# A change to a kernel

A Trainium2 kernel in raw Bass. Each change is traced through the code before it is run; then its result is given, and at the end why.

## The inputs

From the reference program:

~~~python
D_MODEL = 2048
BATCH = 1
SEQ = 256
DEPTH = 2
EPS = 1e-6
LRU_HEADS = 12
LRU_HEAD_DIM = 128
LRU_WIDTH = LRU_HEADS * LRU_HEAD_DIM
CONV_WIDTH = 4
LRU_C = 8.0
DIL_PATTERNS = ((128, 1), (512, 4), (2048, 16))
N_DIL = 3
ATT_HEADS_PER_GROUP = 4
ATT_HEAD_DIM = 128
ATT_HEADS = N_DIL * ATT_HEADS_PER_GROUP
ATT_WIDTH = ATT_HEADS * ATT_HEAD_DIM
ATT_OUT = ATT_HEADS_PER_GROUP * ATT_HEAD_DIM
EVEN_SIZES = (LRU_WIDTH, LRU_WIDTH, ATT_WIDTH, ATT_WIDTH, ATT_WIDTH, ATT_OUT)
EVEN_IN = 2 * LRU_WIDTH + 3 * ATT_WIDTH + ATT_OUT
EVEN_OUT = LRU_WIDTH + ATT_OUT
GLA_HEADS = 4
GLA_DK = 128
GLA_DV = 256
GLA_KW = GLA_HEADS * GLA_DK
GLA_VW = GLA_HEADS * GLA_DV
GLA_RANK = 16
GLA_TAU = 16.0
GLA_CHUNK = 64
SG_GROUPS = 4
SG_GROUP_DIM = 256
SG_WIDTH = SG_GROUPS * SG_GROUP_DIM
SG_CHUNK = 128
ODD_SIZES = (GLA_KW, GLA_KW, GLA_VW, GLA_RANK, GLA_VW, SG_WIDTH, SG_WIDTH, SG_WIDTH)
ODD_IN = 2 * GLA_KW + 2 * GLA_VW + GLA_RANK + 3 * SG_WIDTH
ODD_OUT = GLA_VW + SG_WIDTH
def setup_inputs(seed=0):
    out = dict(first_inputs(seed))
    for name, value in second_inputs(seed + 1).items():
        if name != "x":
            out[name + "_2"] = value
    return out
def setup_inputs(seed=0):
    import zlib
    import numpy as np
    out = dict(_drawn_inputs(seed))
    spreads = {}
    factors = {'hgrn_norm_g_2': 8.0, 'gdn_norm_g_2': 8.0, 'nsa_cmp_pos_2': 6.089}
    for name, (base, spread) in spreads.items():
        noise = np.random.default_rng([zlib.crc32(name.encode()), seed]).standard_normal(out[name].shape)
        drawn = base * np.exp(spread * noise) if base else spread * noise
        out[name] = __import__('jax').numpy.asarray(drawn.astype(out[name].dtype))
    for name, factor in factors.items():
        out[name] = (out[name] * factor).astype(out[name].dtype)
    return out
~~~

## The kernel

This version passes the check below. Parts that the changes do not touch are left out, as marked.

~~~python
from contextlib import ExitStack
import numpy as np
import concourse.bass as bass
from concourse import mybir
F32 = mybir.dt.float32
F32R = mybir.dt.float32r
I32 = mybir.dt.int32
ALU = mybir.AluOpType
ACT = mybir.ActivationFunctionType
AX = mybir.AxisListType
MUL, ADD, SUB, MAX, MIN = ALU.mult, ALU.add, ALU.subtract, ALU.max, ALU.min
D = 2048
# ... lines 13 to 22 left out
C_ID = 0
C_ZERO = 128
C_TRI = 256
# ... lines 26 to 34 left out
COL_AT = {}
# ... lines 36 to 71 left out
def bc(ap, shape):
    return ap.to_broadcast(shape)
def inst(ap, i):
# ... lines 75 to 80 stand in the diff
    return ap.rearrange("p (m n) -> p m n", n=2 * h)[:, :, 0:h]
def mixed(a, b, h):
    n = a.shape[1]
    return bass.AP(a.tensor, a.offset, [list(a.ap[0]), [2 * h, n // (2 * h)], [b.offset - a.offset + h, 2], [1, h]])
def packed(ap, h):
    return ap.rearrange("p (m n) -> p m n", n=h)
def skew(n, m):
    for t in range(n + m - 1):
        yield [(s, t - s) for s in reversed(range(m)) if 0 <= t - s < n]
# ... lines 90 to 132 left out
class Memory:
# ... lines 134 to 142 left out
        self.cst = sb("cst", [128, whole(C_N)])
# ... lines 144 to 148 left out
        self.ident = self.cst[:, C_ID:C_ID + 128]
        self.tri = self.cst[:, C_TRI:C_TRI + 128]
# ... lines 151 to 165 left out
    def c(self, name, i=0, n=1):
        at, _ = COL_AT[name]
        return self.col[:, at + i:at + i + n]
    def lev(self, level):
        return self.cst[:, C_LEV + level * 128:C_LEV + (level + 1) * 128]
    def cell(self, n, *key):
# ... lines 172 to 175 left out
        at = self.cells[key]
# ... lines 177 to 201 left out
        self.l2_at = sb("at", [128, 1024])
        self.l2_ac = sb("ac", [128, 512])
        self.l2_hn = sb("hn", [128, 1024])
        self.l2_vn = sb("vn", [128, 1024])
        self.l2_w = sb("ws", [128, 512])
        self.l2_e3 = sb("e3", [128, 1024])[:, :]
        self.l2_e = [self.l2_ee[:, 0, :], self.l2_ee[:, 1, :], self.l2_e3]
        self.l2_fn = self.l2_vt[:, :, :].rearrange("p a n -> p (a n)")
    def layer3(self, own):
        ar = self.sb("l3", [128, 20864], F32, own)[:, :]
        at = [0]
        def take(n):
            o = at[0]
            at[0] += n
            assert at[0] <= 20864, at
            return ar[:, o:o + n]
        self.l3_gn = take(256)
        self.l3_sm = take(128)[:, 0:96].rearrange("p (a n) -> p a n", a=2)
        oall = take(4096)
        self.l3_o = [oall[:, i * 1024:(i + 1) * 1024].rearrange("p (a n) -> p a n", a=2) for i in range(4)]
# ... lines 222 to 233 left out
        zm = take(4096)
        self.l3_z = zm[:, 0:12 * 260].rearrange("p (c n) -> p c n", c=12)
# ... lines 236 to 242 stand in the diff
        self.l3_v = [qfv[g][:, 2048:3072].rearrange("p (a n) -> p a n", a=2) for g in range(2)]
        self.l3_m = zm.rearrange("p (a n) -> p a n", a=2)
        self.l3_ho = self.l3_k.rearrange("p (a n) -> p a n", a=2)
    def ffn(self, own):
        self.f_hh = self.sb("fhh", [128, 24, 256], F32R, own)
        self.f_hl = self.sb("fhl", [128, 24, 256], F32R, own)
        self.f_m = self.sb("fm", [128, 2, D], F32, own)
        self.f_g = self.sb("fg", [128, D], F32, own)[:, :]
# ... lines 251 to 273 left out
class Lane:
# ... lines 275 to 277 left out
        self.used = self.fed = 0
# ... lines 279 to 283 left out
    def wait_ge(self, *event):
        if event not in self.k.value:
            assert not self.k.counted, event
            return
        name, n = self.k.value[event]
        if self.seen.get(name, 0) < n:
            self.seen[name] = n
            self.e.wait_ge(self.k.sem(name), n)
    def up(self, name, *key, frees=()):
        self.last = self.k.add(name, 1, key)
        for b in frees:
            self.k.value["free", b.i, b.n] = self.last
        return self.k.sem(self.last[0]), 1
    def landed(self, name, *key, also=()):
        value = self.k.add(name, 16, key)
        for event in also:
# ... lines 300 to 307 left out
    def bank(self, *key):
        return self.k.banks[key]
# ... lines 310 to 339 left out
    def split(self, i):
        pass
# ... lines 342 to 349 left out
class Sync(Lane):
    def tiles(self, t0, t1):
        m = self.m
        for i, (name, ti, off, w, total) in enumerate(m.pieces):
            t = m.tile_of[i]
            if off or not t0 <= t < t1:
                continue
            if t >= NRAW:
                self.wait_ge("lo", m.last_piece[t - NRAW])
            src = m.a[name] if ti is None else m.a[name][ti]
            self.e.dma_start(m.raw[t % NRAW][:, 0:total], src).then_inc(*self.landed(f"raw{t % NRAW}", t))
# ... lines 361 to 379 left out
        for i, (tt, n0, n1) in enumerate(((0, 0, 2), (0, 2, 4), (1, 0, 2), (1, 2, 3), (1, 3, 4))):
# ... lines 381 to 384 left out
class Pool(Lane):
# ... lines 386 to 390 left out
    def load(self, name, out, in_, *events):
        for event in events:
            self.wait_ge(*event)
        self.e.dma_start(out, in_).then_inc(*self.landed("l_" + name))
    def headnorm(self, nh, tag):
        for tt in range(2):
            self.rsqrt(nh, tag, tt)
# ... lines 398 to 406 left out
    def layer2(self):
# ... lines 408 to 413 left out
        self.headnorm(4, "gla")
        for tt in range(2):
            self.rsqrt(4, "gate", tt)
        self.load("fn", m.l2_fn, a["final_norm"], ("acc", "od_out", 0, 3), ("turn_lo", "l2_u", 6))
        self.rsqrt(2, "fin")
# ... lines 419 to 425 stand in the diff
            else:
                self.wait_ge("gd_lm", H, level - 1)
            self.e.tensor_tensor(heads(m.l3_dt[:, 0:512]), heads(m.l3_mx[:, 512:1024]),
                                 bc(m.lev(level).unsqueeze(1), [128, 4, 128]), MUL).then_inc(*self.up("gd_mask", H, level))
    def layer3(self):
        m, a = self.m, self.m.a
        self.wait_all("l2")
        self.load("gn", m.l3_gn, a["gn3"])
        self.rsqrt(2, "x2")
        self.inverse_masks(0)
        self.headnorm(4, "gd0")
# ... lines 437 to 471 left out
class Scalar(Lane):
    def split(self, i):
        m = self.m
        name, ti, off, w, total = m.pieces[i]
        t = m.tile_of[i]
        if i:
            self.wait_ge(f"raw{t % NRAW}", t)
        if i == 0:
            self.wait_ge("raw_first")
        if i >= NSPLIT:
            self.wait_ge("used", i - NSPLIT)
            self.wait_ge("lo", i - NSPLIT)
        self.e.activation(m.hi[i % NSPLIT][:, 0:w], m.raw[t % NRAW][:, off:off + w], ACT.Copy).then_inc(*self.up("hi", i))
# ... lines 485 to 503 left out
        for tt in range(2):
# ... lines 505 to 564 left out
    def boundary(self, tag, part, nbs, src, root, norm=None, name=None):
# ... lines 566 to 585 left out
    def turn(self, tag, c0, nch, read):
        m, e = self.m, self.e
        for c in range(0, nch, 2):
# ... lines 589 to 591 left out
            e.activation(m.xhi[:, c0 + c:c0 + c + 2, :], halves(b.t), ACT.Copy).then_inc(*self.up("turn_hi", tag, c))
            yield
    def to_lhs(self, tag, src, c, n, *events):
        m = self.m
        for event in events:
            self.wait_ge(*event)
        self.e.activation(m.xhi[:, c:c + n, :], src, ACT.Copy).then_inc(*self.up("lhs_hi", tag, c))
    def evict(self, out, tag, nb, q, scale=None, func=ACT.Copy):
        self.wait_ge("acc", tag, nb)
        b = self.bank("acc", tag, nb, q)
        src = halves(b.t) if len(out.shape) == 3 else b.t
        kw = {} if scale is None else {"scale": scale}
        self.e.activation(out, src, func, **kw).then_inc(*self.up("evicted", tag, nb, q, frees=[b]))
    def out_part(self, tag, part, ks, dst=None, last=False, first=True, norm=None, held=False):
        m, e = self.m, self.e
        for nb in range(2 if held else 4):
            self.proj(len(ks))
            ns = slice(nb * 512, (nb + 1) * 512)
            for tt in range(2):
                xs = (m.x if dst is None else dst)[:, tt, ns]
                if dst is not None and first:
                    self.wait_ge("acc", tag, part, nb)
                    b = self.bank("acc", tag, part, nb, tt)
                    e.activation(xs, b.t, ACT.Copy).then_inc(*self.up("evicted", tag, nb, tt, frees=[b]))
                if last:
                    self.square(norm, tt, nb, xs, "out", tag, part, nb, tt)
    def headnorm(self, tag, o, nh, dv, sq, *events):
        n = nh * dv
        for tt in range(2):
            for event in events:
                self.wait_ge(*event)
            out = sq[tt] if isinstance(sq, list) else sq[:, tt * n:(tt + 1) * n]
            self.e.activation(out, o[:, tt, :], ACT.Square).then_inc(*self.up("hn_sq", tag, tt))
            yield
# ... lines 626 to 667 stand in the diff
        m, e = self.m, self.e
        gain = lambda c: m.c("ev_norm", c)
        for i in range(2):
            self.split(i)
# ... lines 672 to 684 left out
        e.activation(s1, s1, ACT.Exp, scale=-1.0).then_inc(*self.up("lam_exp"))
        self.wait_ge("lam_exp")
        e.activation(s1, s1, ACT.Ln, bias=1.0).then_inc(*self.up("lam_ln"))
# ... lines 688 to 723 left out
        R, I, TH = m.l1_r, m.l1_i, m.l1_xa
        c8 = m.cell(12, "lam_c8")
        for now in skew(12, 3):
# ... lines 727 to 821 left out
    def tokens(self, tag, dst, last=False):
# ... lines 823 to 831 left out
    def gla_attention(self):
        m, e = self.m, self.e
        o, Ac = m.l2_ee, m.l2_ac
# ... lines 835 to 847 left out
        for tt in range(2):
# ... lines 849 to 861 left out
        e.activation(ab, ab, ACT.Exp, scale=-1.0).then_inc(*self.up("gla_exp"))
        self.wait_ge("gla_exp")
        e.activation(ab, ab, ACT.Ln, bias=1.0).then_inc(*self.up("gla_ln"))
# ... lines 865 to 872 left out
        for tt in range(2):
# ... lines 874 to 878 left out
        for tt in range(2):
            self.wait_ge("evicted", "l2_vd", 1, 1)
            e.activation(m.l2_vd[:, tt, :], m.l2_vd[:, tt, :], ACT.Gelu_apprx_tanh).then_inc(*self.up("l2_gelu_v", tt))
        for tt in range(2):
# ... lines 883 to 895 left out
        for tt in range(2):
            self.wait_ge("evicted", "l2_u", 1, 1)
            e.activation(m.l2_u[:, tt, :], m.l2_u[:, tt, :], ACT.Gelu_apprx_tanh).then_inc(*self.up("l2_gelu_u", tt))
        for tt in range(2):
# ... lines 900 to 902 left out
        for tt in range(2):
# ... lines 904 to 906 left out
    def layer3(self):
        m, e = self.m, self.e
        e1 = m.cell(8, "lb_e")
# ... lines 910 to 956 left out
    def block_tokens(self, dst, tag, nb, z=None):
# ... lines 958 to 961 left out
        for tt in range(2):
# ... lines 963 to 983 left out
    def gdn(self, H):
# ... lines 985 to 1012 left out
        for hh in range(0, 4, 2):
# ... lines 1014 to 1021 left out
        for now in skew(4, 3):
# ... lines 1023 to 1038 left out
        for now in skew(4, 3):
# ... lines 1040 to 1043 left out
        for now in skew(8, 2):
            yield
        yield
        for g in range(2):
            self.wait_ge("gd_tT", H, g)
            b = self.bank("gd_tT", H, g)
            e.activation(Tm[:, g * 512:(g + 1) * 512], b.t, ACT.Copy).then_inc(*self.up("gd_tm", H, 0, g, frees=[b]))
        for level in range(1, 7):
# ... lines 1052 to 1057 left out
            e.activation(DT[:, 512:1024].rearrange("p (m c n) -> p m c n", c=2, n=w), mixed(Tm[:, 512:1024], Tt[:, 0:512], w),
                         ACT.Copy).then_inc(*self.up("gd_mix", H, level))
            self.wait_ge("gd_lm", H, level)
            b = self.bank("gd_lm", H, level)
            e.activation(U[:, 0:512], b.t, ACT.Copy).then_inc(*self.up("gd_mx", H, level, frees=[b]))
# ... lines 1063 to 1066 left out
        e.activation(U[:, 0:512], b.t, ACT.Copy).then_inc(*self.up("gd_u", H, 0, frees=[b]))
# ... lines 1068 to 1071 left out
        e.activation(U[:, 512:1024], b.t, ACT.Copy).then_inc(*self.up("gd_u", H, 1, frees=[b]))
        self.f.add("mid")
        yield
        for tt in range(2):
            self.wait_ge("gd_o", H, tt)
            b = self.bank("gd_o", H, tt)
            e.activation(m.l3_vb[:, tt, :], b.t, ACT.Copy).then_inc(*self.up("gd_out", H, tt, frees=[b]))
        yield from self.headnorm(f"gd{H}", m.l3_vb, 4, 128, DT, ("gd_out", H, 1))
# ... lines 1080 to 1098 stand in the diff
    def layer4(self):
        m, e = self.m, self.e
        for tag, dst in (("l4_vs", m.l4_vs), ("l4_vw", m.l4_vw)):
# ... lines 1102 to 1114 left out
        self.wait_ge("scaled", "l4_small", 0, 0)
# ... lines 1116 to 1119 left out
        e.activation(m.l4_gl[:, :, :], b.t[:, 0:128].rearrange("p (a n) -> p a n", a=2)[:, :, 0:48], ACT.Copy).then_inc(
# ... lines 1121 to 1135 left out
    def heads(self, n):
        while ("o", 8 * n + 7) not in self.f:
            self.step()
        for k in range(4 * n, 4 * n + 4, 2):
            self.to_lhs("l4", self.m.l4_q[:, k:k + 2, :], k, 2, ("acc", "l4_q", 3), ("l4_o", 2 * (k + 1) + 1))
    def compress(self):
        m, e = self.m, self.e
        for which in range(2):
# ... lines 1144 to 1196 left out
        for tt in range(2):
# ... lines 1198 to 1252 left out
class Vector(Lane):
    def split(self, i):
        m = self.m
        name, ti, off, w, total = m.pieces[i]
        t = m.tile_of[i]
        self.wait_ge("hi", i)
        self.e.tensor_tensor(m.lo[i % NSPLIT][:, 0:w], m.raw[t % NRAW][:, off:off + w],
                             m.hi[i % NSPLIT][:, 0:w].bitcast(F32), SUB).then_inc(*self.up("lo", i))
# ... lines 1261 to 1283 left out
        for tt in range(2):
# ... lines 1285 to 1391 left out
    def boundary(self, tag, part, nbs, src, root, gpost, loaded, out, norm=None, name=None):
# ... lines 1393 to 1430 left out
        for nb, tt in ((2, 1), (3, 0), (3, 1)):
# ... lines 1432 to 1447 left out
        self.e.tensor_tensor(out, b.t[0:n, 0:256], self.m.rb[0:n, :], MUL).then_inc(*self.up("scaled", tag, 0, 0, frees=[b]))
# ... lines 1449 to 1462 left out
    def add(self, dst, tag, part, nb, tt, event="acc"):
# ... lines 1464 to 1467 left out
    def out_part(self, tag, part, ks, dst=None, last=False, first=True, norm=None, gpost=None, loaded=None, held=False):
# ... lines 1469 to 1489 left out
    def headnorm(self, tag, o, nh, dv, gb, gate, sq, *events):
        m, e = self.m, self.e
        n = nh * dv
        for tt in range(2):
            s = sq[tt] if isinstance(sq, list) else sq[:, tt * n:(tt + 1) * n]
            self.wait_ge("hn_sq", tag, tt)
            e.tensor_reduce(m.cell(nh, "sum", tag, tt), s.rearrange("p (h e) -> p h e", h=nh), AX.X, ADD).then_inc(
                *self.up("sum", tag, tt))
            self.mean_root(nh, 1.0 / dv, tag, tt)
            yield
        for tt in range(2):
            r = m.cell(nh, "rs", tag, tt)
            oo = o[:, tt, :].rearrange("p (h e) -> p h e", h=nh)
            self.wait_ge("rstd", tag, tt)
            e.tensor_tensor(oo, oo, bc(r.unsqueeze(2), [128, nh, dv]), MUL).then_inc(*self.up("hn", tag, tt, 0))
            if tag == "gla":
                yield
            self.wait_ge("hn", tag, tt, 0)
            for event in events:
                self.wait_ge(*event)
            g = gb if gb.shape[1] == n else bc(gb.unsqueeze(1), [128, nh, dv])
            w = o[:, tt, :] if gb.shape[1] == n else oo
            e.tensor_tensor(w, w, g, MUL).then_inc(*self.up("hn", tag, tt, 1))
            yield
            self.wait_ge("hn", tag, tt, 1)
            e.tensor_tensor(o[:, tt, :], o[:, tt, :], gate[:, tt, :], MUL).then_inc(*self.up("hn", tag, tt, 2))
            yield
    def gated_norm(self, tag, o, gb, n, sq):
        m, e = self.m, self.e
        gate = m.l3_o[n]
        self.wait_ge("evicted", "l3_g", n, 1)
        self.wait_ge("l_gn")
        for tt in range(2):
            g4 = gate[:, tt, :].rearrange("p (h e) -> p h e", h=4)
            e.tensor_tensor(g4, g4, bc(gb.unsqueeze(1), [128, 4, 128]), MUL).then_inc(*self.up("hn", tag, tt))
        for tt in range(2):
            self.wait_ge("hn_sq", tag, tt)
            e.tensor_reduce(m.cell(4, "sum", tag, tt), sq[:, tt * 512:(tt + 1) * 512].rearrange("p (h e) -> p h e", h=4),
                            AX.X, ADD).then_inc(*self.up("sum", tag, tt))
            self.mean_root(4, 1.0 / 128, tag, tt)
            yield
        for tt in range(2):
            r = m.cell(4, "rs", tag, tt)
            self.wait_ge("rstd", tag, tt)
            self.wait_ge("hn", tag, tt)
            for h in range(4):
                hs = slice(h * 128, (h + 1) * 128)
                t = e.scalar_tensor_tensor(out=gate[:, tt, hs], in0=o[:, tt, hs], scalar=r[:, h:h + 1], in1=gate[:, tt, hs],
                                           op0=MUL, op1=MUL)
# ... lines 1539 to 1587 stand in the diff
        gain = lambda c: m.c("ev_norm", c)
        for i in range(2):
            self.split(i)
# ... lines 1591 to 1609 left out
        e.scalar_tensor_tensor(out=s1, in0=lam, scalar=-1.0, in1=lam, op0=MUL, op1=MAX).then_inc(*self.up("lam", "abs"))
        e.tensor_scalar(s2, lam, -1.0, 0.0, MUL, MAX).then_inc(*self.up("lam", "neg"))
        self.wait_ge("lam", "neg")
        self.wait_ge("lam_ln")
        e.tensor_tensor(s2, s1, s2, ADD).then_inc(*self.up("lam", "sum"))
# ... lines 1615 to 1623 left out
        for tag, dst, scale in (("l1_q", m.l1_r, SQ), ("l1_k", m.l1_i, None)):
# ... lines 1625 to 1653 left out
        R, I, TH, xa, xc, ga = m.l1_r, m.l1_i, m.l1_xa, m.l1_xa, m.l1_xc, m.l1_ga
        for now in skew(12, 3):
# ... lines 1656 to 1747 left out
        for tag, dst, scale in (("l2_q", m.l2_q, SQ), ("l2_k", m.l2_k, None)):
# ... lines 1749 to 1774 left out
    def gla_attention(self):
        m, e = self.m, self.e
        b, At, q, k = m.l2_b[:, :], m.l2_at[:, :], m.l2_q[:, :], m.l2_k[:, :]
# ... lines 1778 to 1784 left out
        B = pairs(b, 64)
        ref = bc(B[:, :, 63:64], [128, 8, 64])
# ... lines 1787 to 1800 left out
        for n in range(2):
            for g in range(2):
# ... lines 1803 to 1809 left out
                ts = slice(64 * n, 128)
# ... lines 1811 to 1830 left out
        b, at = m.l2_b, m.l2_at
# ... lines 1832 to 1864 left out
        for tt in range(2):
# ... lines 1866 to 1875 left out
        for tt in range(2):
# ... lines 1877 to 1898 left out
        for tt in range(2):
# ... lines 1900 to 1913 left out
    def layer3(self):
        m, e = self.m, self.e
        lgt = m.c("lb", 0, 8)
        e1, e2, lb, oml = (m.cell(8, "lb_" + n) for n in ("e", "r", "b", "o"))
        e.tensor_tensor(e1, lgt, lgt, SUB).then_inc(*self.up("lb", 0))
# ... lines 1919 to 1921 left out
        e.tensor_tensor(e1, e1, e2, MUL).then_inc(*self.up("lb", 2))
        self.wait_ge("lb", 2)
        e.tensor_tensor(lb, e1, e1, SUB).then_inc(*self.up("lb", 3))
        self.wait_ge("lb", 3)
        e.tensor_scalar(oml, lb, -1.0, 1.0, MUL, ADD).then_inc(*self.up("lb", 4))
# ... lines 1927 to 2003 left out
    def start_inverse(self, H, tt):
        m, e = self.m, self.e
        L4 = m.l3_lt.rearrange("p (h b t) -> p h b t", h=4, b=3)
        T = m.l3_tt[:, tt * 512:(tt + 1) * 512].rearrange("p (h t) -> p h t", h=4)
# ... lines 2008 to 2012 left out
    def gdn(self, H):
# ... lines 2014 to 2016 left out
        hd = H * 4
# ... lines 2018 to 2034 left out
        for hh in range(0, 4, 2):
# ... lines 2036 to 2053 left out
        for now in skew(4, 3):
# ... lines 2055 to 2062 left out
        for now in skew(4, 3):
# ... lines 2064 to 2092 left out
        for now in skew(8, 2):
# ... lines 2094 to 2112 left out
        for level in range(1, 7):
# ... lines 2114 to 2121 left out
            if level < 6:
                T, P = mixed(Tm[:, a], Tt[:, b], w), two(bk.t)
            else:
                T, P = later(Tt[:, b], w), later(bk.t, w)
            e.tensor_tensor(T, T, P, SUB).then_inc(*self.up("gd_tn", H, level, frees=[bk]))
            bk = self.bank("gd_new", H, level)
            self.wait_ge("gd_new", H, level)
            if level < 6:
                T, P = mixed(Tm[:, b], Tt[:, a], w), two(bk.t)
            else:
                T, P = later(Tt[:, a], w), later(bk.t, w)
            e.tensor_tensor(T, T, P, SUB).then_inc(*self.up("gd_tt", H, level, frees=[bk]))
        yield
        yield
        bk = self.bank("gd_lu", H)
        self.wait_ge("gd_lu", H)
        e.tensor_tensor(vb[:, 1, :], vb[:, 1, :], bk.t, SUB).then_inc(*self.up("gd_v1", H, frees=[bk]))
        yield
        self.f.add("mid")
        yield
        yield from self.gated_norm(f"gd{H}", vb, m.l3_gn[:, 128:256], 2 + H, DT)
# ... lines 2143 to 2178 stand in the diff
    def layer4(self):
        m, e = self.m, self.e
        self.proj(4)
        for i, (tag, dst) in enumerate((("l4_kc", m.l4_kc), ("l4_vc", m.l4_vc), ("l4_ks", m.l4_ks), ("l4_kw", m.l4_kw))):
# ... lines 2183 to 2218 left out
        for which, src, tag in ((0, m.l4_kc, "l4_kc"), (1, m.l4_vc, "l4_vc")):
# ... lines 2220 to 2233 left out
    def attention4(self):
        m, e = self.m, self.e
        dm = m.l4_dm
        for t in range(32 * 2 + 5):
            if t >= 6 and t % 2 == 0 and (t - 6) // 2 < 32:
                self.f.add(("o", (t - 6) // 2))
            if t >= 1 and t % 2 == 1 and (t - 1) // 2 < 32:
# ... lines 2241 to 2244 left out
                b0, b1 = self.bank("l4_scores", it, 0), self.bank("l4_scores", it, 1)
# ... lines 2246 to 2285 left out
    def turned(self, tag, i, nb):
        m = self.m
        yield
        for tt in range(2):
            hs = m.f_hh[:, 4 * i:4 * i + 4, tt * 128:(tt + 1) * 128]
# ... lines 2291 to 2337 left out
class Tensor(Lane):
# ... lines 2339 to 2342 left out
    def take(self, ring, *key):
        i = self.turns[ring] % 4 + (0 if ring == "acc" else 4)
        self.turns[ring] += 1
        b = Bank(i, self.uses[i], self.m.banks[i])
        self.uses[i] += 1
        self.k.banks[key] = b
        if b.n:
            self.wait_ge("free", i, b.n - 1)
        return b
    def mm(self, out, l, r, start=True, stop=True):
        return self.e.matmul(out, l, r, start=start, stop=stop, skip_group_check=True)
# ... lines 2354 to 2366 left out
        self.mm(b[tt].t, a, wh, start=first, stop=False)
        self.mm(b[tt].t, a, wl, start=False, stop=False)
        return self.mm(b[tt].t, c, wh, start=False, stop=last)
    def two_tiles(self, name, tiles, ready, lhs=None, turn=None):
# ... lines 2371 to 2373 left out
        for tt in range(2):
# ... lines 2375 to 2397 left out
    def project(self, tag, name, tiles, mode, ready=None, lhs=None, ks=None, head=None, tail=0):
# ... lines 2399 to 2406 left out
        for i in range(2 if head else 0, n - tail):
            ti = tiles[i]
            for hf in range(2):
                p, h, l = self.expect(name, ti, hf * HALF)
                for j in range(2):
# ... lines 2412 to 2414 left out
                    first, last = (i, hf, j) == (0, 0, 0), (i, hf, j) == (n - 1, 1, 1)
# ... lines 2416 to 2525 left out
    def turn(self, tag, src, nch, *event):
        m = self.m
        for c in range(0, nch, 2):
            b = self.take("ps", "turn", tag, c)
            self.wait_ge(*event)
# ... lines 2531 to 2536 left out
    def small_first(self, n, event, *source):
        m = self.m
        b = self.take("ps", event)
        self.wait_ge(*source)
        for tt in range(2):
            t = self.e.transpose(b.t[:, tt * 64:tt * 64 + n], m.sq[0:n, tt * 128:(tt + 1) * 128], m.ident[0:n, 0:n])
        t.then_inc(*self.up(event))
    def out_part(self, tag, part, name, ks, ready, held=False):
        for nb in range(4):
            if held and nb > 1:
                continue
            self.project((tag, part, nb), name, [nb * 4 + k for k in ks], "A", ready, ks=ks)
        if held:
# ... lines 2550 to 2599 stand in the diff
        for i in range(2):
            self.x_turn("x0", i, "x_in")
# ... lines 2602 to 2604 left out
        for nb in range(3):
            block("l1_xa", nb, nb, "B")
        self.bg(self.lru(), R1[0])
        for nb in range(3):
            block("l1_ga", nb, 3 + nb, "B")
# ... lines 2610 to 2630 left out
        for now in skew(12, 3):
# ... lines 2632 to 2648 left out
    def attention1(self):
        m = self.m
        for t in range(8 * 2 + 5):
            if t >= 5 and t % 2 == 1 and (t - 5) // 2 < 8:
# ... lines 2653 to 2658 left out
                for g in range(3):
                    for x in range(kt):
                        i = g * kt + x
                        hd = g * 4 + j
# ... lines 2663 to 2712 left out
    def gla_attention(self):
        m = self.m
        At, Ac, v = m.l2_at, m.l2_ac, m.l2_vt
# ... lines 2716 to 2730 left out
        for tt in range(2):
            for g in range(0, 4, 2):
                bk = self.take("ps", "da_o", "gla", tt, g)
                for i in range(2):
                    hd = g + i
# ... lines 2736 to 2769 left out
        for tt in range(2):
# ... lines 2771 to 2832 left out
    def gdn(self, H):
# ... lines 2834 to 2836 left out
        hs = lambda h: slice(h * 128, (h + 1) * 128)
        hd = H * 4
# ... lines 2839 to 2845 left out
        for hh in range(0, 4, 2):
# ... lines 2847 to 2862 left out
        for now in skew(4, 3):
# ... lines 2864 to 2869 left out
        for now in skew(4, 3):
# ... lines 2871 to 2883 left out
        for now in skew(8, 2):
# ... lines 2885 to 2931 left out
        bk = self.take("ps", "gd_u0", H)
# ... lines 2933 to 2937 left out
        bk = self.take("ps", "gd_lu", H)
# ... lines 2939 to 2943 left out
        bk = self.take("ps", "gd_u1", H)
# ... lines 2945 to 2949 left out
        for tt in range(2):
            bk = self.take("ps", "gd_o", H, tt)
            self.wait_ge("gd_u", H, 1)
            for h in range(4):
                d = h * 384
                if tt == 0:
                    t = self.mm(bk.t[:, hs(h)], AT[:, d:d + 128], Mx[:, hs(h)], start=h == 0)
                else:
                    self.mm(bk.t[:, hs(h)], AT[:, d + 128:d + 256], Mx[:, hs(h)], start=h == 0, stop=False)
                    t = self.mm(bk.t[:, hs(h)], AT[:, d + 256:d + 384], Mx[:, 512 + h * 128:640 + h * 128], start=False)
# ... lines 2960 to 2962 left out
        for i in range(6):
            yield
# ... lines 2965 to 2974 stand in the diff
        self.ends(f"hg{g}")
        if g:
            yield from self.turn("l3_o1", m.l3_o[1], 4, "l3_o", 1, 1)
    def layer4(self):
# ... lines 2979 to 2983 left out
        for tag, i in (("l4_kc", 4), ("l4_vc", 5), ("l4_ks", 6), ("l4_kw", 8)):
            block(tag, 0, i, "B")
# ... lines 2986 to 3009 left out
        for which in range(2):
# ... lines 3011 to 3035 left out
    def attention4(self):
        m = self.m
        for t in range(32 * 2 + 5):
# ... lines 3039 to 3054 left out
            if t >= 4 and t % 2 == 0 and (t - 4) // 2 < 32:
                it = (t - 4) // 2
                s = m.l4_s[it % 3]
                b0, b1 = (self.take("ps", "l4_pT", it, i) for i in range(2))
# ... lines 3059 to 3062 left out
            if t % 2 == 0 and t // 2 < 32:
# ... lines 3064 to 3069 left out
                b0, b1 = (self.take("ps", "l4_scores", it, i) for i in range(2))
# ... lines 3071 to 3079 left out
        for tt in range(2):
# ... lines 3081 to 3087 left out
    def ffn(self, layer):
# ... lines 3089 to 3092 left out
        for half, blocks in enumerate((range(0, 6), range(6, 11))):
# ... lines 3094 to 3099 left out
            for nb in range(4):
                at = nb * 11 + half * 6
# ... lines 3102 to 3114 left out
def schedule():
    out = []
    def tiles(name, r):
        for t in r:
            out.extend([(name, t, 0, HALF, TILE), (name, t, HALF, HALF, TILE)])
# ... lines 3120 to 3169 left out
def arrange(i):
    def tiles(w, cols=None):
        k, n = w.shape
        return np.ascontiguousarray(w.reshape(k // 512, 4, 128, n // 512, 512).transpose(3, 0, 2, 1, 4)
                                    .reshape(-1, 128, TILE))
# ... lines 3175 to 3239 left out
~~~

## The check

Each version is built for the chip and then run in the instruction-level simulator with its race detector on. The run must end, and the outputs must be finite and agree with the reference within bounds. A version can fail by a data race, a semaphore race, a deadlock, NaN or inf, wrong values, a read of memory that it has not written, or a refusal by the build. The simulator fills memory that was never written with NaN and refuses most reads of bytes that still belong to an earlier tile.

## Change 1, to the kernel above

~~~diff
--- before.py
+++ after.py
@@ -75,6 +75,10 @@
     return ap[:, i * 128:(i + 1) * 128]
 def halves(ap):
     return ap.rearrange("p (c n) -> p c n", c=2)
+def by_tile(ap):
+    return ap.rearrange("p (h a t) -> p a h t", h=4, a=2)
+def heads(ap):
+    return ap.rearrange("p (h t) -> p h t", t=128)
 def later(ap, h):
     return ap.rearrange("p (m n) -> p m n", n=2 * h)[:, :, h:2 * h]
 def first(ap, h):
@@ -236,7 +240,10 @@
         at[0] = base
         self.l3_k, e1, e2, self.l3_ha = (take(1024) for _ in range(4))
         self.l3_hc = take(512)
-        self.l3_e = [e1, e2, take(1024)]
+        e3 = take(1024)
+        self.l3_s, self.l3_t, self.l3_d = self.l3_k, e1, e2
+        self.l3_c, self.l3_y = e3[:, 0:512], [self.l3_hc, e3[:, 512:1024]]
+        self.l3_hsq = e1
         at[0] = base + 8704
         qfv = [zm[:, 0:3072], take(3072)]
         self.l3_q, self.l3_f = ([qfv[g][:, i * 1024:(i + 1) * 1024] for g in range(2)] for i in range(2))
@@ -419,7 +426,6 @@
         self.ends("l2")
     def inverse_masks(self, H):
         m = self.m
-        heads = lambda ap: ap.rearrange("p (h t) -> p h t", h=4)
         for level in range(1, 7):
             if level == 1:
                 self.wait_ge("gd_l2", H)
@@ -626,42 +632,37 @@
         for tt in range(2):
             yield
             yield
-    def decay_attention(self, tag, o, nh, dv, E, At, Ac):
-        e = self.e
-        At3 = At.rearrange("p (i t) -> p i t", t=128)
-        for now in skew(9, 4):
+    def decayed(self, tag, g):
+        m, e = self.m, self.e
+        for now in skew(9, 3):
             for s, it in now:
-                if s == 0 and it > 1:
-                    X = E[(it - 1) % 3]
-                    self.wait_ge("da_diff", tag, it)
-                    e.activation(X, X, ACT.Exp).then_inc(*self.up("da_exp", tag, it))
-                if s == 3 and it in (6, 7):
-                    self.wait_ge("da_mm", tag, it, 0)
-                    self.wait_ge(*(("da_put", tag, 5, 0) if it == 6 else ("da_block", tag, 6, 1)))
-                    b = self.bank("da_mm", tag, it, 0)
-                    src = b.t.rearrange("p (i t) -> p i t", t=64)
-                    h = 1 << (it - 1)
-                    for j in range(64 // h):
-                        ps = slice(2 * h * j, 2 * h * j + h)
-                        e.activation(At3[ps, :, 2 * h * j + h:2 * h * j + 2 * h], src[ps, :, j * h:(j + 1) * h],
-                                     ACT.Copy).then_inc(*self.up("da_block", tag, it, j, frees=[b] if it + j == 7 else ()))
-                if s == 3 and it == 8:
-                    for g in range(nh // 4):
-                        self.wait_ge("da_mm", tag, 8, g)
-                        b = self.bank("da_mm", tag, 8, g)
-                        e.activation(Ac[:, g * 512:(g + 1) * 512], b.t, ACT.Copy).then_inc(
-                            *self.up("da_cross", tag, g, frees=[b]))
-            yield
-        yield
-        yield
-        per = 512 // dv
-        for tt in range(2):
-            for g in range(0, nh, per):
-                yield
-                self.wait_ge("da_o", tag, tt, g)
-                b = self.bank("da_o", tag, tt, g)
-                e.activation(o[:, tt, g * dv:(g + per) * dv], b.t, ACT.Copy).then_inc(
-                    *self.up("da_out", tag, tt, g, frees=[b]))
+                h = 1 << max(it - 1, 0)
+                if s == 0 and 0 < it < 8:
+                    self.wait_ge("da_up", tag, it)
+                    if it > 2:
+                        self.wait_ge("da_mm", tag, it - 2)
+                    e.activation(m.l3_y[it % 2].rearrange("p (m c n) -> p m c n", c=2, n=h),
+                                 mixed(m.l3_s[:, 0:512], m.l3_t[:, 512:1024], h), ACT.Copy).then_inc(
+                        *self.up("da_y", tag, it))
+                if s == 2 and it in (6, 7):
+                    self.wait_ge("da_mm", tag, it)
+                    self.wait_ge(*(("da_put", tag, 5) if it == 6 else ("da_block", tag, 6, 3)))
+                    b = self.bank("da_mm", tag, it)
+                    src, dst = heads(b.t), heads(m.l3_c)
+                    for j in range(128 // h):
+                        ps, ts = slice(j * h, j * h + h), slice((j ^ 1) * h, (j ^ 1) * h + h)
+                        e.activation(dst[ps, :, ts], src[ps, :, ts], ACT.Copy).then_inc(
+                            *self.up("da_block", tag, it, j, frees=[b] if j + 1 == 128 // h else ()))
+                if s == 2 and it == 8:
+                    self.wait_ge("da_mm", tag, 8)
+                    b = self.bank("da_mm", tag, 8)
+                    e.activation(m.l3_hc, b.t, ACT.Copy).then_inc(*self.up("da_cross", tag, frees=[b]))
+            yield
+        for tt in range(2):
+            yield
+            self.wait_ge("da_o", tag, tt)
+            b = self.bank("da_o", tag, tt)
+            e.activation(m.l3_ho[:, tt, :], b.t, ACT.Copy).then_inc(*self.up("da_out", tag, tt, frees=[b]))
     def ln_set(self):
         self.e.preload_act_table_set(LNEXP)
     def layer1(self):
@@ -1080,19 +1081,14 @@
         self.ends(f"gd{H}")
     def hgrn(self, g):
         m, e = self.m, self.e
-        f, At = m.l3_f[g], m.l3_ha
-        before = "gd1" if g == 0 else "hg0"
+        f = m.l3_f[g]
         self.wait_ge("scaled", "l3_f", g, 1)
         e.activation(f, f, ACT.Sigmoid).then_inc(*self.up("hg_sig", g))
         yield
-        self.ln_set()
-        self.wait_ge("hg", g, "floor")
-        e.activation(At, At, ACT.Ln).then_inc(*self.up("hg_ln", g))
-        yield
-        yield
-        yield from self.decay_attention(f"hg{g}", m.l3_ho, 4, 128, m.l3_e, At, m.l3_hc)
-        yield
-        yield from self.headnorm(f"hg{g}", m.l3_ho, 4, 128, m.l3_e[0], ("da_out", f"hg{g}", 1, 0))
+        yield
+        yield from self.decayed(f"hg{g}", g)
+        yield
+        yield from self.headnorm(f"hg{g}", m.l3_ho, 4, 128, m.l3_hsq, ("da_out", f"hg{g}", 1))
         self.ends(f"hg{g}")
         if g:
             yield from self.turn("l3_o1", 4, 4, lambda c: ("acc", "l3_v", 1))
@@ -1539,49 +1535,56 @@
             t.then_inc(*self.up("l3_o", n, tt))
             yield
             yield
-    def decay_attention(self, tag, q, k, b, nh, E, At, *events):
-        m, e = self.m, self.e
-        nI = nh * 2
-        for event in events:
-            self.wait_ge(*event)
-        e.memset(At[:, 0:nI * 128], 0.0).then_inc(*self.up("da_zero", tag))
-        for now in skew(9, 4):
+    def decayed(self, tag, g):
+        m, e = self.m, self.e
+        S, T, C, At = m.l3_s, m.l3_t, m.l3_c, m.l3_ha
+        ident, strict = (m.cst[:, c:c + 128] for c in (C_ID, C_TRI - 1))
+        four = lambda ap: bc(ap.unsqueeze(1), [128, 4, 128])
+        D, at = m.l3_d, 0
+        for now in skew(9, 3):
             for s, it in now:
-                h = 1 << max(it - 1, 0)
-                r3 = lambda ap: ap.rearrange("p (m n) -> p m n", n=2 * h)
-                X3 = r3(E[(it - 1) % 3])
                 if s == 0 and it > 1:
-                    B, w = r3(b), nh * 256 // (2 * h)
-                    ref = bc(B[:, :, h - 1:h], [128, w, h])
-                    if it > 3:
-                        self.wait_ge("da_mm", tag, it - 3, 0)
-                    e.tensor_tensor(X3[:, :, 0:h], ref, B[:, :, 0:h], SUB)
-                    e.tensor_tensor(X3[:, :, h:2 * h], B[:, :, h:2 * h], ref, SUB).then_inc(*self.up("da_diff", tag, it))
-                if s == 1 and it > 1:
-                    self.wait_ge("da_exp", tag, it)
-                    e.tensor_tensor(X3[:, :, 0:h], X3[:, :, 0:h], r3(k)[:, :, 0:h], MUL)
-                    e.tensor_tensor(X3[:, :, h:2 * h], X3[:, :, h:2 * h], r3(q)[:, :, h:2 * h], MUL).then_inc(
-                        *self.up("da_mul", tag, it))
-                if s == 3 and it == 0:
-                    self.wait_ge("da_zero", tag)
-                    for g in range(nI // 4):
-                        self.wait_ge("da_mm", tag, it, 4 * g)
-                        bk = self.bank("da_mm", tag, it, 4 * g)
-                        e.copy_predicated(At[:, g * 512:(g + 1) * 512].rearrange("p (i t) -> p i t", i=4),
-                                          bc(m.ident.bitcast(I32).unsqueeze(1), [128, 4, 128]),
-                                          bk.t.rearrange("p (i t) -> p i t", i=4)).then_inc(
-                            *self.up("da_put", tag, it, g, frees=[bk]))
-                if s == 3 and 0 < it < 6:
-                    self.wait_ge("da_mm", tag, it, 0)
-                    self.wait_ge("da_put", tag, it - 1, 1 if it == 1 else 0)
-                    bk = self.bank("da_mm", tag, it, 0)
-                    n = 64 // h
-                    split = lambda ap: ap.rearrange("p (i m n) -> p i m n", i=nI, n=h)
-                    e.copy_predicated(At[:, 0:nI * 128].rearrange("p (i m n) -> p i m n", i=nI, n=2 * h)[:, :, :, h:2 * h],
-                                      bc(later(m.lev(it - 1), h).bitcast(I32).unsqueeze(1), [128, nI, n, h]),
-                                      split(bk.t)).then_inc(*self.up("da_put", tag, it, 0, frees=[bk]))
-            yield
-        for i in range(4):
+                    w = 1 << (it - 2)
+                    n = 1024 // (2 * w)
+                    pair = D.rearrange("p (m c) -> p m c", c=2)
+                    self.wait_ge("da_mm", tag, it - 1)
+                    if it > 2:
+                        self.wait_ge("da_d", tag, it - 1)
+                    if it < 8:
+                        a, b, i, j = first(S, w), later(T, w), slice(0, n), slice(0, n)
+                    else:
+                        a, b, i, j = first(S[:, 0:512], w), later(T[:, 512:1024], w), slice(0, n // 2), slice(n // 2, n)
+                        n //= 2
+                    e.tensor_tensor(a, a, bc(pair[:, i, 1:2], [128, n, w]), MUL)
+                    e.tensor_tensor(b, b, bc(pair[:, j, 0:1], [128, n, w]), MUL).then_inc(*self.up("da_up", tag, it))
+                    if it < 8:
+                        D = m.l3_f[g][:, at:at + n]
+                        at += n
+                        e.tensor_tensor(D, pair[:, :, 0], pair[:, :, 1], MUL).then_inc(*self.up("da_d", tag, it))
+                if s == 2 and it == 0:
+                    self.wait_ge("da_mm", tag, 0, 1)
+                    b0, b1 = (self.bank("da_mm", tag, 0, tt) for tt in range(2))
+                    e.tensor_tensor(heads(At[:, 0:512]), heads(b0.t), four(ident), MUL).then_inc(
+                        *self.up("da_diag", tag, frees=[b0]))
+                    e.copy_predicated(heads(C), four(ident.bitcast(I32)), heads(b1.t)).then_inc(
+                        *self.up("da_put", tag, 0, frees=[b1]))
+                if s == 2 and 0 < it < 6:
+                    self.wait_ge("da_mm", tag, it)
+                    self.wait_ge("da_put", tag, it - 1)
+                    b = self.bank("da_mm", tag, it)
+                    e.copy_predicated(heads(C), four(m.lev(it - 1).bitcast(I32)), heads(b.t)).then_inc(
+                        *self.up("da_put", tag, it, frees=[b]))
+                if s == 2 and it == 8:
+                    self.wait_ge("da_diag", tag)
+                    self.wait_ge("da_block", tag, 7, 1)
+                    e.copy_predicated(heads(At[:, 0:512]), four(strict.bitcast(I32)), heads(C)).then_inc(
+                        *self.up("da_at", tag, 0))
+                    b = self.bank("da_ct", tag)
+                    self.wait_ge("da_ct", tag)
+                    e.tensor_tensor(heads(At[:, 512:1024]), heads(b.t), four(m.tri), MUL).then_inc(
+                        *self.up("da_at", tag, 1, frees=[b]))
+            yield
+        for tt in range(2):
             yield
     def layer1(self):
         m, e = self.m, self.e
@@ -2143,36 +2146,30 @@
         self.ends(f"gd{H}")
     def hgrn(self, g):
         m, e = self.m, self.e
-        f, At, K = m.l3_f[g], m.l3_ha, m.l3_k
+        f, F = m.l3_f[g], m.l3_d
+        tiles = lambda ap: ap.rearrange("p (a h t) -> p a h t", a=2, h=4)
         lb, oml = m.cell(8, "lb_b"), m.cell(8, "lb_o")
         tag = f"hg{g}"
         before = "gd1" if g == 0 else "hg0"
         self.wait_ge("hg_sig", g)
         self.wait_ge("lb", 4)
-        for h in range(4):
-            s = slice(h * 256, (h + 1) * 256)
-            hh = g * 4 + h
-            e.tensor_scalar(f[:, s], f[:, s], oml[:, hh:hh + 1], lb[:, hh:hh + 1], MUL, ADD).then_inc(
-                *self.up("hg", g, "f", h))
-        yield
-        self.wait_ge("hg", g, "f", 3)
         self.wait_ge("end", "act", before)
         self.wait_ge("end", "pe", before)
-        e.tensor_scalar(K, f, -1.0, 1.0, MUL, ADD).then_inc(*self.up("hg", g, "k"))
-        e.tensor_scalar(At, f, 2.0 ** -63, None, MAX).then_inc(*self.up("hg", g, "floor"))
+        self.wait_ge("l3_o", 0 if g else 3, 1)
+        for h in range(4):
+            hh = g * 4 + h
+            e.tensor_scalar(tiles(F)[:, :, h, :],
+                            f[:, h * 256:(h + 1) * 256].rearrange("p (a t) -> p a t", a=2), oml[:, hh:hh + 1],
+                            lb[:, hh:hh + 1], MUL, ADD).then_inc(*self.up("hg", g, "f", h))
+        yield
+        self.wait_ge("hg", g, "f", 3)
         self.wait_ge("scaled", "l3_q", g, 1)
-        e.tensor_tensor(later(m.l3_e[0], 1), later(m.l3_q[g], 1), later(f, 1), MUL).then_inc(*self.up("da_mul", tag, 1))
-        yield
-        self.wait_ge("hg_ln", g)
-        self.wait_ge("da_mul", tag, 1)
-        self.wait_ge("hg", g, "k")
-        for h in range(4):
-            s = slice(h * 256, (h + 1) * 256)
-            e.tensor_tensor_scan(f[:, s], At[:, s], At[:, s], 0.0, ADD, ALU.bypass).then_inc(*self.up("hg", g, "cum", h))
-        yield
-        yield from self.decay_attention(tag, m.l3_q[g], K, f, 4, m.l3_e, At, ("hg", g, "cum", 3), ("scaled", "l3_q", g, 1))
-        yield
-        yield from self.gated_norm(tag, m.l3_ho, m.l3_gn[:, 0:128], g, m.l3_e[0])
+        e.tensor_scalar(m.l3_s, F, -1.0, 1.0, MUL, ADD)
+        e.tensor_tensor(tiles(m.l3_t), by_tile(m.l3_q[g]), tiles(F), MUL).then_inc(*self.up("da_up", tag, 1))
+        yield
+        yield from self.decayed(tag, g)
+        yield
+        yield from self.gated_norm(tag, m.l3_ho, m.l3_gn[:, 0:128], g, m.l3_hsq)
         self.ends(tag)
         if g:
             yield from self.turn("l3_o1", 4, 4)
@@ -2550,50 +2547,51 @@
             k = ks[0]
             self.two_tiles(name, [((tag, part, nb), nb * 4 + k, 4 * k, True, True) for nb in (2, 3)],
                            lambda c, tt: ready(c))
-    def decay_attention(self, tag, q, k, v, nh, dv, E, At, Ac, v_in, *events):
-        nI = nh * 2
-        for now in skew(9, 4):
+    def decayed(self, tag, g):
+        m = self.m
+        S, T, q, v, C, At = m.l3_s, m.l3_t, m.l3_q[g], m.l3_v[g], m.l3_c, m.l3_ha
+        hs = lambda h: slice(h * 128, (h + 1) * 128)
+        for now in skew(9, 3):
             for s, it in now:
-                if s != 2:
-                    continue
-                if it == 0:
-                    l, r = k, q
-                    for event in events:
-                        self.wait_ge(*event)
-                else:
-                    l = r = E[(it - 1) % 3]
-                    self.wait_ge("da_mul", tag, it)
-                if 0 < it < 8:
-                    bk = self.take("ps", "da_mm", tag, it, 0)
-                    for i in range(nI):
-                        t = self.mm(bk.t[:, i * 64:(i + 1) * 64], inst(k if it == 1 else l, i),
-                                    later(inst(r, i), 1 << (it - 1)), start=i == 0)
-                    t.then_inc(*self.up("da_mm", tag, it, 0))
-                    continue
-                for g in range(0, nI if it < 8 else nh, 4):
-                    bk = self.take("ps", "da_mm", tag, it, g)
-                    for i in range(4):
-                        x, y = (g + i, g + i) if it < 8 else (2 * (g + i), 2 * (g + i) + 1)
-                        t = self.mm(bk.t[:, i * 128:(i + 1) * 128], inst(l, x), inst(r, y), start=i == 0)
-                    t.then_inc(*self.up("da_mm", tag, it, g))
-            yield
-        per = 512 // dv
-        yield
-        yield
-        self.wait_ge("da_block", tag, 7, 0)
-        self.wait_ge("da_cross", tag, nh // 4 - 1)
-        self.wait_ge(*v_in)
-        for tt in range(2):
-            for g in range(0, nh, per):
-                bk = self.take("ps", "da_o", tag, tt, g)
-                for i in range(per):
-                    hd = g + i
-                    out = bk.t[:, i * dv:(i + 1) * dv]
-                    t = self.mm(out, inst(At, hd * 2 + tt), v[:, tt, hd * dv:(hd + 1) * dv], start=i == 0, stop=tt == 0)
-                    if tt == 1:
-                        t = self.mm(out, inst(Ac, hd), v[:, 0, hd * dv:(hd + 1) * dv], start=False)
-                t.then_inc(*self.up("da_o", tag, tt, g))
-                yield
+                if s == 1 and it == 0:
+                    self.wait_ge("da_up", tag, 1)
+                    for tt in range(2):
+                        b = self.take("ps", "da_mm", tag, 0, tt)
+                        for h in range(4):
+                            t = self.mm(b.t[:, hs(h)], inst(S, 4 * tt + h), inst(q, 2 * h + tt), start=h == 0)
+                        t.then_inc(*self.up("da_mm", tag, 0, tt))
+                if s == 1 and 0 < it < 8:
+                    b = self.take("ps", "da_mm", tag, it)
+                    self.wait_ge("da_y", tag, it)
+                    for h in range(4):
+                        t = self.mm(b.t[:, hs(h)], inst(m.l3_y[it % 2], h), mixed(inst(S, 4 + h), inst(T, h), 1 << (it - 1)),
+                                    start=h == 0)
+                    t.then_inc(*self.up("da_mm", tag, it))
+                if s == 1 and it == 8:
+                    b = self.take("ps", "da_mm", tag, 8)
+                    self.wait_ge("da_up", tag, 8)
+                    for h in range(4):
+                        t = self.mm(b.t[:, hs(h)], inst(S, h), inst(T, 4 + h), start=h == 0)
+                    t.then_inc(*self.up("da_mm", tag, 8))
+                if s == 2 and it == 8:
+                    b = self.take("ps", "da_ct", tag)
+                    self.wait_ge("da_block", tag, 7, 1)
+                    for h in range(4):
+                        t = self.e.transpose(b.t[:, hs(h)], inst(C, h), m.ident)
+                    t.then_inc(*self.up("da_ct", tag))
+            yield
+        self.wait_ge("evicted", "l3_v", g, 1)
+        for tt in range(2):
+            b = self.take("ps", "da_o", tag, tt)
+            self.wait_ge("da_at", tag, tt)
+            if tt:
+                self.wait_ge("da_cross", tag)
+            for h in range(4):
+                t = self.mm(b.t[:, hs(h)], inst(At, 4 * tt + h), v[:, tt, hs(h)], start=h == 0, stop=tt == 0)
+                if tt:
+                    t = self.mm(b.t[:, hs(h)], inst(m.l3_hc, h), v[:, 0, hs(h)], start=False)
+            t.then_inc(*self.up("da_o", tag, tt))
+            yield
     def layer1(self):
         m = self.m
         self.wait_ge("ident_in")
@@ -2965,10 +2963,9 @@
         self.ends(f"gd{H}")
     def hgrn(self, g):
         m = self.m
-        for i in range(3):
-            yield
-        yield from self.decay_attention(f"hg{g}", m.l3_q[g], m.l3_k, m.l3_v[g], 4, 128, m.l3_e, m.l3_ha, m.l3_hc,
-                                        ("evicted", "l3_v", g, 1), ("scaled", "l3_q", g, 1), ("hg", g, "cum", 3))
+        for i in range(2):
+            yield
+        yield from self.decayed(f"hg{g}", g)
         yield
         for i in range(6):
             yield
~~~

### Trace

1. Hunks in order.
- Helpers `by_tile` and a module-level `heads` (inner size 128).
- Layout: `l3_e` goes. `l3_s` is `l3_k`, `l3_t` is `e1`, `l3_d` is `e2`, `l3_c` is `e3[:, 0:512]`, `l3_y` is `[l3_hc, e3[:, 512:1024]]`, `l3_hsq` is `e1`.
- Pool: the local `heads` is dropped.
- Scalar: `decayed` replaces `decay_attention`, with events `da_y`, `da_block`, `da_cross`, `da_out`; `hgrn` loses Ln and `ln_set`.
- Vector: `decayed` with `da_up`, `da_d`, `da_diag`, `da_put`, `da_at`; `hgrn` builds F, S and T.
- Tensor: `decayed` with `da_mm`, `da_ct`, `da_o` on the "ps" ring (banks 4 to 7).

2. Space and names. `e3 = take(1024)` sits where the third `l3_e` entry was, so the total is unchanged. `heads` in Pool splits 512 into 4 by 128, as before. The `heads` method of Scalar is an attribute and does not shadow the module function. `first` inside Vector's `decayed` is the module function, since nothing local has that name.

3. Layout of F. `f` is (h a t); `tiles(F)[:, :, h, :]` is [128,2,128], matching `f[:, h*256:(h+1)*256]` split with a=2. So F, S and T are (a h t), and `by_tile(q)` turns q the same way. PE uses `inst(q, 2 * h + tt)` beside `inst(S, 4 * tt + h)`: the same head and tile.

4. Mathematics of one level. At it=1, S is 1-F and T is q·F, with h=1. At it=2, w=1, n=512: the first of each pair of S is multiplied by the second's F, the second of each pair of T by the first's F. Afterwards S decays to the end of its 2-block and T from the start of its own, which is what h=2 needs. At it=5, w=8, n=64: D has 128 entries, viewed as 64 pairs. At it=8, w=64, n=8 and D has 16 entries; `i` is pairs 0..3 (tile 0), `j` pairs 4..7 (tile 1), each operand [128,4,64]. Shapes agree. The D stores take 512+256+128+64+32+16=1008 of the 1024 in `l3_f[g]`.

5. What C holds. `mixed` takes `a` at first halves and `b` at second halves. `y` therefore has S of tile 0 in first halves and T of tile 1 in second halves; the moving operand has S of tile 1, then T of tile 0. Output at row first, column later is S0·T0, stored (s,t). Row later, column first is T1·S1, stored (t,s). So C's upper half is tile 0 already transposed, and its lower half is tile 1 not transposed. `mixed` needs one tensor under both arguments: S and T both come from `ar`; offset differences 1536 and 512 are valid steps along a partition.

6. Do the masks cover both halves? `copy_predicated` with `m.lev(it - 1)` for it 1..5 needs `lev` set on both sides of the diagonal. The constant lines are left out. `inverse_masks` multiplies the full 128 columns by `m.lev(level)` for a scheme that mixes `Tm` and `Tt`, which fits a two-sided mask but does not prove it. It 6 and 7 copy blocks (j, j^1) for every j: 4 blocks at h=32, 2 at h=64, partition starts at multiples of 32. Given a two-sided mask, every off-diagonal element of C is written.

7. Is C read before it is filled? `copy_predicated(heads(C), ...)` at it=0 leaves other positions with older contents, and no memset precedes it. Levels 1 to 7 replace these before the first reads of C, the transpose and `da_at` 0, both after `("da_block", tag, 7, 1)`. Multiplication by zero is not used on stale contents: the diagonal of tile 0 is `b0.t` times ident, with b0 freshly written by four matmuls.

8. Final masks. `strict` is `cst[:, 255:383]`: column 0 is the last column of the block at `C_ZERO`, the rest is tri shifted right by one. If tri keeps s<=t, strict keeps s<t. `At[:, 0:512]` gets diag plus strict C. `At[:, 512:1024]` is the transpose of C times tri, diagonal included from `da_put` 0. Both are (s,t), as `inst(At, 4 * tt + h)` needs for lhsT. The contents of tri are left out, but the two uses agree with one orientation.

9. Races on S and T. Vector's it=2 update waits `("da_mm", tag, 1)`; that PE group waited `da_y` 1, and ACT waited `da_up` 1, so the earlier reads are over. The diagonal group is earlier on PE: the Trainium skill's TensorE page says matmuls start and complete in program order. The first multiply has no increment; the `da_up` of the one behind it covers both, VectorE being strict FIFO and the increment firing on completion. The later D step reads a D guarded by `da_d` it-1.

10. Races on `l3_y`. It=3 reuses the buffer of it=1 and waits `da_mm` 1. `da_cross` writes `l3_hc`, last used as y at it=6; it waits `da_mm` 8, later on PE. `l3_ho` overlays S: `da_out` waits `da_o`, behind `da_mm` 8. `l3_hsq` overlays T: headnorm waits `("da_out", tag, 1)`, the key the new code increments.

11. Carry-over. Vector waits the ends of act and pe, and `("l3_o", 0 if g else 3, 1)`, before writing F. gd1's gated norm uses n=3 and hg0's uses 0, so Vector's own late reads are ordered too. ACT and PE enter through `da_up` 1. D overwrites `f` only after `("hg", g, "f", 3)`.

12. PSUM banks. Ring order: 0/0, 0/1, it 1..8, ct, o0, o1. Each is freed once: diag, put 0, puts 1..5, block 6 j=3, block 7 j=1, cross, `da_at` 1, `da_out`. It 3 takes the bank of 0/0, freed at Vector's t=2. In each bank only the first matmul has start, so the other columns overwrite where the bits were cleared. The ct transposes are 4-byte and address separate columns.

13. Deadlock. Within a slot the chain is PE mm(it), Vector up(it+1), ACT y(it+1), then PE in the next slot. PE's ct at t=10 needs ACT's block 7 at t=9, which needs mm 7 at t=8. Counting slots for hg0: PE 2+11+2+1+6=22; Vector 2+11+2+1+6=22; so the earlier end waits at the start of hg1 meet ends emitted by then. The foreground lines are left out, but no cycle appears in the printed ones.

14. Operands. Products read one PSUM input; GpSimd gets none. The ACT and PE views have three free dimensions. Partition starts match. Removing the floor and Ln leaves products of values in [0,1], which can only underflow to zero; no NaN arises.

15. Weighing. No fault is established. The riskiest new access is the partial fill of unzeroed C, closed by the wait on `da_block` 7 j=1 once all levels have written it. The remaining doubt is the left-out `lev` and `tri` constants, whose failure would give wrong values. The forecast is a pass.

Verdict before the run: it passes the check (chance of passing: 81 in 100).

### Result

The version passed the check. It also gave the right result on a Trainium2 chip.

## Why change 1 passed

A near version failed with a data race:

~~~text
RaceCondition: Single-core race (core 0)
WRITE(l3) without proper synchronization with prior op READ(l3) which is DVE instruction #1016, but this WRITE is only synchronized with DVE instructions through #1015.
Prior Instruction I-27013 : DVE TensorScalarPtr wait:S[hn]>=9 out=[dt.float32@l3_set+3456:[[20864, 128], [1, 128]]] in=[dt.float32@l3_set+6528:[[20864, 128], [1, 128]], dt.float32@st_set+532:[[768, 128], [1, 1]], dt.float32@l3_set+3456:[[20864, 128], [1, 128]]] op0=AluOpType.mult reverse0=False op1=AluOpType.mult reverse1=False apply_transpose=False is_tensor_scalar_addr=False is_scalar_tensor_tensor=True is_tensor_tensor_scan=False negate_second_output=False 
[cut]
~~~

From that version to this one:

~~~diff
--- before.py
+++ after.py
@@ -2156,4 +2156,5 @@
         self.wait_ge("end", "act", before)
         self.wait_ge("end", "pe", before)
+        self.wait_ge("l3_o", 0 if g else 3, 1)
         for h in range(4):
             hh = g * 4 + h
~~~

The riskiest access is the first write into `F = m.l3_d`: the tail of the previous gated norm on the same engine may still be reading the arena `l3`. `self.wait_ge("end", "act", before)` and `("end", "pe", before)` cover ACT and PE only. `self.wait_ge("l3_o", 0 if g else 3, 1)` adds Vector's own last `scalar_tensor_tensor`: gd1 normalises into `m.l3_o[3]`, hg0 into `m.l3_o[0]`.

The near version lacks only that line. Its message names the prior operation as DVE TensorScalarPtr, reading `l3` at 6528 and 3456. 3456 is 384 + 3·1024, the start of `m.l3_o[3]`, so this is the first product of gd1's gated norm, and 6528 is its input `o`. The later write is cut; it is likely the `tensor_scalar` into `tiles(F)`, whose address depends on a left-out `base`. Each group of four products increments only on its last one, so waiting on `l3_o` 3, 1 covers them all.

The rule comes from the message, whose cut part would name the writer, read with the added line: to the race detector, a Vector write like this one, into bytes that an earlier Vector instruction reads, needs a wait or an explicit drain. The Trainium skill's Vector engine page documents stale read-after-write on one engine, but measures no such write-after-read, so harm on a chip is unclear.

The trace in hindsight. The forecast was right. Step 11 decided it: it names the `l3_o` wait, matches n=3 and n=0 to the two turns, and concludes that "Vector's own late reads are ordered too". The near version's race is what appears without it. Step 15 ranked the unzeroed C as riskier; that order is not borne out by the near version, though its closing line holds. Recounted: 1008 entries of D, 22 slots on PE and on Vector, and offsets 1536 and 512 all hold.

Steps 6, 8 and 13 rested on left-out lines (the contents of `lev` and `tri`, the foreground schedule). The pass settles the open doubts for this version: the masks serve both halves, and no deadlock appears.

To carry over. When a change moves an engine's first write into an arena to an earlier point or another buffer, check that it waits on that same engine's last reads of the previous stage, not only on the ends of the other engines.
